# A change to a kernel

A Trainium2 kernel in Tile. Each change is traced through the code before it is run; then its result is given, and at the end why.

## The inputs

From the reference program:

~~~python
D_MODEL = 1024
BATCH = 1
SEQ = 512
DEPTH = 2
S5_WIDTH = D_MODEL // 2
S5_GROUP = 16
S5_GROUPS = S5_WIDTH // S5_GROUP
S5_STATE = 64
DT_MIN = 1e-3
DT_MAX = 1e-1
SB_WIDTH = D_MODEL - S5_WIDTH
SB_HEAD_DIM = 64
SB_HEADS = SB_WIDTH // SB_HEAD_DIM
SB_BLOCK = 128
EVEN_IN = S5_WIDTH + 3 * SB_WIDTH
CONV_WIDTH = D_MODEL
CONV_SIZE = 31
FFN_HIDDEN = 4 * D_MODEL
N_EVEN = (DEPTH + 1) // 2
N_ODD = DEPTH // 2
DEEPNORM_ALPHA = (2 * DEPTH) ** 0.25
DEEPNORM_BETA = (8 * DEPTH) ** -0.25
LN_EPS = 1e-5
kernel_name = "s5_stickbreak_conformer_deepnorm_hybrid"
~~~

The reference program's inputs, by name, type and shape:

~~~text
x: float32 [1, 512, 1024]
ln1_g: float32 [2, 1024]
ln1_b: float32 [2, 1024]
ln2_g: float32 [2, 1024]
ln2_b: float32 [2, 1024]
ffn_w1: float32 [2, 1024, 4096]
ffn_b1: float32 [2, 4096]
ffn_w2: float32 [2, 4096, 1024]
ffn_b2: float32 [2, 1024]
mix_w_in: float32 [1, 1024, 2048]
mix_b_in: float32 [1, 2048]
s5_lambda_re: float32 [1, 32, 64]
s5_lambda_im: float32 [1, 32, 64]
s5_log_dt: float32 [1, 32]
s5_b_re: float32 [1, 32, 64, 16]
s5_b_im: float32 [1, 32, 64, 16]
s5_c_re: float32 [1, 32, 16, 64]
s5_c_im: float32 [1, 32, 16, 64]
s5_d: float32 [1, 512]
s5_w_glu: float32 [1, 512, 1024]
s5_b_glu: float32 [1, 1024]
mix_w_out: float32 [1, 1024, 1024]
mix_b_out: float32 [1, 1024]
conv_w_pw1: float32 [1, 1024, 2048]
conv_b_pw1: float32 [1, 2048]
conv_w_dw: float32 [1, 31, 1024]
conv_b_dw: float32 [1, 1024]
conv_ln_g: float32 [1, 1024]
conv_ln_b: float32 [1, 1024]
conv_w_pw2: float32 [1, 1024, 1024]
conv_b_pw2: float32 [1, 1024]
~~~

## The kernel

This version passes the check below.

~~~python
import math
from contextlib import ExitStack
import concourse.bass as bass
import concourse.tile as tile
from concourse import mybir
from concourse.masks import make_identity
from concourse._compat import with_exitstack
F32 = mybir.dt.float32
F32R = mybir.dt.float32r
I32 = mybir.dt.int32
AF = mybir.ActivationFunctionType
ALU = mybir.AluOpType
PSUM = bass.MemoryType.PSUM
P = 128
T = 512
H = 256
D = 1024
KT = D // P
ALPHA = 4.0 ** 0.25
EPS = 1e-5
MAGIC = 12582912.0
LOG2E = 1.4426950408889634
LN2HI = 0.693359375
LN2LO = -2.12194440e-4
INV2PI = 0.15915494309189535
C1 = 6.28125
C2 = 0.0019350051879882812
C3 = 3.0199159819e-07
TWOPI = 6.2831850
GELU_C = 0.7978845608028654
GELU_A = 0.044715
CONV = 31
PE_TAPS = ((10,) * 6 + (12, 14), (10,) * 6 + (14, 14))
DBUFS = 6
SPLIT_TILES = 2
GLU_FIRST = True
FFN_BLOCKS = ((8, 8, 8, 8), (8, 8, 8, 4, 4))
LEAD = 5
MIX_BUFS = (3, 4, 1, 4, 3)
ORDER = "q0 s0 s1 q1 a0 s2 s3 q2 gelu a1 q3 a2 glu a3".split()
class Weights:
    def __init__(self, tc, ahead):
        self.tc, self.nc, self.ahead = tc, tc.nc, ahead
        self.slots, self.units, self.raw, self.urgent, self.fence = [], [], None, True, None
        self.done, self.got, self.chunk, self.ready = 0, 0, {}, {}
    def add_slots(self, pool, n):
        self.slots += [(pool, len(self.slots) + i) for i in range(n)]
    def prep_to(self, n):
        if self.urgent:
            with self.tc.high_priority():
                self._prep(n)
        else:
            self._prep(n)
    def _prep(self, n):
        nc = self.nc
        while self.done < min(n, len(self.units)):
            key, src, nk, ncol, off, width = self.units[self.done]
            if key not in self.chunk:
                raw = self.raw.tile([P, nk, width], F32, tag="raw", name=f"raw{self.done}", bufs=2)
                nc.sync.dma_start(raw, src)
                self.chunk[key] = raw
            raw = self.chunk[key][:, :, off : off + ncol]
            pool, s = self.slots[self.done % len(self.slots)]
            hi = pool.tile([P, nk, ncol], F32R, tag=f"whi{s}", name=f"whi{self.done}", bufs=1)
            lo = pool.tile([P, nk, ncol], F32R, tag=f"wlo{s}", name=f"wlo{self.done}", bufs=1)
            i0 = nc.scalar.copy(hi, raw).ins
            i1 = nc.vector.tensor_sub(lo, raw, hi.bitcast(F32)).ins
            if self.fence:
                self.tc.add_manual_dep(i0, self.fence[0], NOSYNC, reason="behind the layer norm")
                self.tc.add_manual_dep(i1, self.fence[1], NOSYNC, reason="behind the layer norm")
            self.ready[self.done] = (hi, lo)
            self.done += 1
    def next(self):
        self.prep_to(self.got + 1 + self.ahead)
        r = self.ready.pop(self.got)
        self.got += 1
        return r
def units_of(name, w, k0, nk, cols, width):
    ncol = 1024 // nk
    out = []
    for c in cols:
        base = c // width * width
        src = w[k0 * P : (k0 + nk) * P, base : base + width].rearrange("(k p) n -> p k n", p=P)
        out.append(((name, k0, base), src, nk, ncol, c - base, width))
    return out
SET = {AF.Sin: "trig_and_small", AF.Exp: "natural_log_exp_and_others", AF.Ln: "natural_log_exp_and_others",
       AF.Tanh: "sigmoid_and_others", AF.Sigmoid: "sigmoid_and_others", AF.Silu: "silu_and_others",
       AF.Abs_reciprocal_sqrt: "abs_reciprocal_sqrt_and_small"}
NOSYNC = mybir.DependencyInfo(mybir.DependencyClass.NoSync, mybir.DependencyReason.DATA)
class Act:
    def __init__(self, tc):
        self.tc, self.nc, self.cur, self.load, self.run = tc, tc.nc, None, None, []
    def __call__(self, out, in_, func, **kw):
        want = SET.get(func)
        if want is None:
            return self.nc.scalar.activation(out, in_, func, **kw).ins
        if want != self.cur:
            load = self.nc.scalar.preload_act_table_set(want).ins
            for name in self.run:
                self.tc.add_manual_dep(load, name, NOSYNC, reason="table set")
            self.cur, self.load, self.run = want, load, []
        ins = self.nc.scalar.activation(out, in_, func, **kw).ins
        self.tc.add_manual_dep(ins, self.load.name, NOSYNC, reason="table set")
        self.run.append(ins.name)
@with_exitstack
def kernel_body(ctx: ExitStack, tc: tile.TileContext, a: dict, out: bass.AP):
    nc = tc.nc
    act = Act(tc)
    V, S, G, PE = nc.vector, nc.scalar, nc.gpsimd, nc.tensor
    cst = ctx.enter_context(tc.tile_pool(name="cst", bufs=1))
    pgp = ctx.enter_context(tc.tile_pool(name="pgp", bufs=1))
    def const(shape, name, dt=F32):
        return cst.tile(shape, dt, tag=name, name=name)
    def page(name, dt=F32R):
        return pgp.tile([P, T], dt, tag="pg", name=name, bufs=24)
    X = [const([P, T], f"X{j}") for j in range(KT)]
    ident = const([P, P], "ident")
    make_identity(nc, ident)
    cf = const([P, P], "cf")
    ones = const([P, P], "ones")
    negs = const([P, P], "negs", F32R)
    tri = const([P, P], "tri", F32R)
    V.memset(ones, 1.0 / D)
    V.memset(cf, -1.0)
    V.tensor_copy(negs, cf)
    G.affine_select(cf, cf, pattern=[[-1, P]], compare_op=ALU.is_ge, fill=0.0, base=0, channel_multiplier=1)
    V.tensor_copy(tri, cf)
    cb = const([P, 2], "cb")
    V.memset(cb[:, 0:1], EPS)
    V.memset(cb[:, 1:2], math.pi / 2)
    eps_c, hpi_c = cb[:, 0:1], cb[:, 1:2]
    vecs = ["s5_b_glu", "mix_b_out", "ln1_g", "ln1_b", "ln2_g", "ln2_b", "ffn_b1", "ffn_b2",
            "conv_b_pw1", "conv_b_dw", "conv_ln_g", "conv_ln_b", "conv_b_pw2"]
    vrow, nrow = {}, 0
    for n in vecs:
        vrow[n] = nrow
        nrow += a[n].shape[0] * a[n].shape[1] // P
    PV = const([P, nrow], "PV")
    bq8 = const([P, 4], "bq8")
    PB = const([P, 16], "PB")
    def pv(n, i):
        if n == "mix_b_in":
            return PB[:, i : i + 1]
        return PV[:, vrow[n] + i : vrow[n] + i + 1]
    def split(hi, lo, src, eng=None):
        S.copy(hi, src)
        (eng or V).tensor_sub(lo, src, hi.bitcast(F32))
    def gemm(ps, w, ksl, xs, c0, c1, start=True, stop=True):
        hi, lo = w
        n = len(xs)
        for k in range(n):
            xh, xl = xs[k]
            for i, (u, v) in enumerate(((hi, xh), (hi, xl), (lo, xh))):
                PE.matmul(ps[:, c0:c1], u[:, k, ksl], v[:, c0:c1],
                          start=start and k == 0 and i == 0, stop=stop and k == n - 1 and i == 2)
    wpool = ctx.enter_context(tc.tile_pool(name="mw", bufs=1))
    mix = ExitStack()
    mps = mix.enter_context(tc.tile_pool(name="mps", bufs=2, space=PSUM))
    att = mix.enter_context(tc.tile_pool(name="att", bufs=2))
    s5 = mix.enter_context(tc.tile_pool(name="s5", bufs=1))
    w_in, w_glu, w_out = a["mix_w_in"][0], a["s5_w_glu"][0], a["mix_w_out"][0]
    units = units_of("u", w_in, 0, 8, range(0, 512, 128), 128)
    for o in ORDER:
        if o[0] == "q":
            for s in range(1, 4):
                units += units_of("qkv", w_in, 0, 8, [512 * s + 128 * int(o[1])], 128)
        elif o == "glu":
            for j in range(2):
                units += units_of("glu", w_glu, 0, 4, [256 * j], 256)
                units += units_of("glu", w_glu, 0, 4, [512 + 256 * j], 256)
    units += units_of("mo", w_out, 0, 4, range(0, D, 256), 256)
    def psum(tag, name, bufs):
        return mps.tile([P, T], F32, tag=tag, name=name, bufs=bufs)
    def mm(name):
        return psum("mm", name, MIX_BUFS[0])
    def zz(name):
        return psum("z", name, MIX_BUFS[1])
    def s5ps(name):
        return psum("z", name, MIX_BUFS[1])
    nat = s5.tile([96, P], F32, tag="nat", name="nat")
    V.memset(nat, 0.0)
    brow = s5.tile([16, P], F32, tag="brow", name="brow")
    S.dma_start(nat[0:16, :], a["s5_lambda_re"][0].rearrange("(r g) n -> r (g n)", g=2))
    S.dma_start(nat[16:32, :], a["s5_lambda_im"][0].rearrange("(r g) n -> r (g n)", g=2))
    nsm = s5.tile([96, 34], F32, tag="nsm", name="nsm")
    S.dma_start(nsm[32:48, 0:2], a["s5_log_dt"][0].rearrange("(r g) -> r g", g=2))
    S.dma_start(nsm[64:80, 0:32], a["s5_d"][0].rearrange("(r f) -> r f", f=32))
    S.dma_start(brow, a["mix_b_in"].rearrange("a (r f) -> (a r) f", f=P))
    V.tensor_copy(nat[32:48].rearrange("r (g n) -> r g n", g=2), nsm[32:48, 0:2].unsqueeze(2).broadcast_to([16, 2, 64]))
    V.tensor_copy(nat[64:80].rearrange("r (t f) -> r t f", t=4), nsm[64:80, 0:32].unsqueeze(1).broadcast_to([16, 4, 32]))
    xin = []
    with tc.high_priority():
        for j in range(KT):
            xt = att.tile([P, 4, P], F32, tag=("spt", "wt", "q", "k")[j % 4], name=f"xin{j}", bufs=(MIX_BUFS[3], MIX_BUFS[4], 2, 2)[j % 4])
            nc.sync.dma_start(xt, a["x"][0][:, P * j : P * (j + 1)].rearrange("(b p) f -> p b f", p=P))
            xin.append(xt)
    W = Weights(tc, 2)
    W.add_slots(wpool, 3)
    W.raw, W.units = s5, units
    W._prep(2)
    Braw = s5.tile([P, 2, 16, 16], F32, tag="Braw", name="Braw")
    Craw = [s5.tile([P, 4, P], F32, tag="sp", name=f"Craw{i}", bufs=6) for i in range(2)]
    for i, n in enumerate(("re", "im")):
        nc.sync.dma_start(Braw[:, i], a[f"s5_b_{n}"][0].rearrange("(r g) n q -> (g n) r q", g=2))
        csrc = a[f"s5_c_{n}"][0].rearrange("(i g) p n -> (g p) i n", i=4)
        for h in range(2):
            nc.sync.dma_start(Craw[i][:, :, h * 64 : (h + 1) * 64], csrc)
    rows = s5.tile([P, 2, P], F32, tag="sp", name="rows", bufs=6)
    V.memset(rows, 0.0)
    for n in vecs:
        src = a[n].rearrange("a (r f) -> (a r) f", f=P)
        r0, m = vrow[n], a[n].shape[0] * a[n].shape[1] // P
        done = 0
        while done < m:
            half, at = divmod(r0 + done, P)
            c = min(m - done, P - at)
            nc.sync.dma_start(rows[at : at + c, half, :], src[done : done + c])
            done += c
    parp = zz("parp")
    PE.transpose(parp[:, :96], nat, ident[:96, :96])
    PE.transpose(parp[:, 96:112], brow, ident[:16, :16])
    par = s5.tile([P, 96], F32, tag="par", name="par")
    V.tensor_copy(par, parp[:, :96])
    V.tensor_copy(PB, parp[:, 96:112])
    V.tensor_scalar(bq8, PB[:, 4:8], 0.125, None, op0=ALU.mult)
    xs = []
    for j in range(KT):
        ps = (mm if j % 2 else s5ps)(f"xT{j}")
        for b in range(4):
            last = PE.transpose(ps[:, b * P : (b + 1) * P], xin[j][:, b, :], ident).ins
        xh, xl = page(f"x0h{j}"), page(f"x0l{j}")
        split(xh, xl, ps)
        G.tensor_tensor(X[j], xh.bitcast(F32), xl.bitcast(F32), op=ALU.add)
        xs.append((xh, xl))
    Cd = s5.tile([P, 2, 16, 16], F32, tag="Cd", name="Cd")
    with tc.issue_after(last):
        for i in range(2):
            cp = zz(f"cp{i}")
            for b in range(4):
                PE.transpose(cp[:, b * P : (b + 1) * P], Craw[i][:, b, :], ident)
            cv = cp.rearrange("p (r g q) -> p r g q", g=2, q=16)
            for h in range(2):
                hp = slice(h * 64, h * 64 + 64)
                V.tensor_copy(Cd[hp, i], cv[hp, :, h, :])
    LR, LI, LDT, DD = par[:, 0:16], par[:, 16:32], par[:, 32:48], par[:, 64:80]
    cnt = [0]
    def small(w=16, dt=F32):
        cnt[0] += 1
        return s5.tile([P, w], dt, tag=f"sm{cnt[0]}", name=f"sm{cnt[0]}")
    def ts(o, x, s1, s2, op0, op1):
        V.tensor_scalar(o, x, s1, s2, op0=op0, op1=op1)
        return o
    def tt(o, x, y, op):
        V.tensor_tensor(o, x, y, op=op)
        return o
    def stt(o, x, s, y, op0, op1):
        V.scalar_tensor_tensor(o, x, s, y, op0=op0, op1=op1)
        return o
    def exps(x):
        xc = ts(small(), x, -87.0, 88.0, ALU.max, ALU.min)
        k = ts(small(), xc, LOG2E, MAGIC, ALU.mult, ALU.add)
        ts(k, k, MAGIC, None, ALU.subtract, ALU.bypass)
        r = stt(small(), k, -LN2HI, xc, ALU.mult, ALU.add)
        stt(r, k, -LN2LO, r, ALU.mult, ALU.add)
        s = ts(small(), r, 1.0 / math.factorial(8), None, ALU.mult, ALU.bypass)
        for n in range(7, 0, -1):
            stt(s, s, 1.0 / math.factorial(n), r, ALU.add, ALU.mult)
        ki = ts(small(16, I32), k, 127.0, 8388608.0, ALU.add, ALU.mult)
        p2 = ki.bitcast(F32)
        e = stt(small(), s, 1.0, p2, ALU.add, ALU.mult)
        m = tt(small(), s, p2, ALU.mult)
        em1 = stt(small(), p2, -1.0, m, ALU.add, ALU.add)
        return e, em1
    ts(LR, LR, -1e-4, None, ALU.min, ALU.bypass)
    dt, _ = exps(LDT)
    er, em1 = exps(tt(small(), LR, dt, ALU.mult))
    th = tt(small(), LI, dt, ALU.mult)
    kk = ts(small(), th, INV2PI, MAGIC, ALU.mult, ALU.add)
    ts(kk, kk, MAGIC, None, ALU.subtract, ALU.bypass)
    for c in (C1, C2, C3):
        stt(th, kk, -c, th, ALU.mult, ALU.add)
    sn, cs, ab = small(), small(), small()
    act(sn, th, AF.Sin, scale=0.5)
    act(ab, th, AF.Abs)
    act(cs, ab, AF.Sin, bias=hpi_c, scale=-0.5)
    t1 = tt(small(), er, sn, ALU.mult)
    mi = stt(small(), t1, 2.0, cs, ALU.mult, ALU.mult)
    tt(t1, t1, sn, ALU.mult)
    mr = stt(small(), t1, -2.0, em1, ALU.mult, ALU.add)
    d2, t2 = small(), small()
    tt(d2, LR, LR, ALU.mult)
    tt(t2, LI, LI, ALU.mult)
    tt(d2, d2, t2, ALU.add)
    V.reciprocal(d2, d2)
    cr, ci = small(), small()
    tt(cr, mr, LR, ALU.mult)
    tt(t2, mi, LI, ALU.mult)
    tt(cr, cr, t2, ALU.add)
    tt(cr, cr, d2, ALU.mult)
    tt(ci, mi, LR, ALU.mult)
    tt(t2, mr, LI, ALU.mult)
    tt(ci, ci, t2, ALU.subtract)
    tt(ci, ci, d2, ALU.mult)
    PW = s5.tile([P, 2, 5, 16], F32, tag="PW", name="PW")
    V.memset(PW[:, 0, 0, :], 1.0)
    V.memset(PW[:, 1, 0, :], 0.0)
    ts(PW[:, 0, 1, :], mr, 1.0, None, ALU.add, ALU.bypass)
    V.tensor_copy(PW[:, 1, 1, :], mi)
    def cmul(oR, oI, xR, xI, yR, yI, shape):
        m = [s5.tile(shape, F32, tag=f"cm{len(shape)}{i}", name="cm") for i in range(2)]
        tt(m[0], xR, yR, ALU.mult)
        tt(m[1], xI, yI, ALU.mult)
        oR(m[0], m[1])
        tt(m[0], xR, yI, ALU.mult)
        tt(m[1], xI, yR, ALU.mult)
        oI(m[0], m[1])
    def sub_to(o):
        return lambda x, y: tt(o, x, y, ALU.subtract)
    def add_to(o):
        return lambda x, y: tt(o, x, y, ALU.add)
    for k in (2, 3, 4):
        h = 1 if k < 4 else 2
        cmul(sub_to(PW[:, 0, k, :]), add_to(PW[:, 1, k, :]), PW[:, 0, k - h, :], PW[:, 1, k - h, :],
             PW[:, 0, h, :], PW[:, 1, h, :], [P, 16])
    EE = s5.tile([P, 2, 4, 16], F32, tag="EE", name="EE")
    crb, cib = cr.unsqueeze(1).broadcast_to([P, 4, 16]), ci.unsqueeze(1).broadcast_to([P, 4, 16])
    def rev(o, op):
        def f(x, y):
            for k in range(4):
                tt(o[:, 3 - k, :], x[:, k, :], y[:, k, :], op)
        return f
    cmul(rev(EE[:, 0], ALU.subtract), rev(EE[:, 1], ALU.add), PW[:, 0, 0:4, :], PW[:, 1, 0:4, :], crb, cib, [P, 4, 16])
    r4, u4, uh, ul = small(), small(), small(), small()
    tt(r4, er, er, ALU.mult)
    tt(r4, r4, r4, ALU.mult)
    ts(u4, th, 4.0 * INV2PI, None, ALU.mult, ALU.bypass)
    ts(kk, u4, MAGIC, MAGIC, ALU.add, ALU.subtract)
    tt(u4, u4, kk, ALU.subtract)
    ts(uh, u4, 4096.0, MAGIC, ALU.mult, ALU.add)
    ts(uh, uh, MAGIC, 1.0 / 4096.0, ALU.subtract, ALU.mult)
    tt(ul, u4, uh, ALU.subtract)
    cii = s5.tile([P, P], I32, tag="cii", name="cii")
    G.iota(cii, pattern=[[1, P]], base=0, channel_multiplier=0)
    cix = s5.tile([P, P], F32, tag="cix", name="cix")
    V.tensor_copy(cix, cii)
    def q4(x, q):
        return x[:, 4 * q : 4 * q + 4]
    def spage(name, tag="sp", bufs=6):
        return s5.tile([P, 4, P], F32, tag=tag, name=name, bufs=bufs)
    tabs = []
    for q in range(4):
        fa, fb, fr = spage(f"fa{q}"), spage(f"fb{q}"), spage(f"fr{q}")
        cb4 = cix.unsqueeze(1).broadcast_to([P, 4, P])
        V.tensor_tensor(fa, cb4, q4(uh, q).unsqueeze(2).broadcast_to([P, 4, P]), op=ALU.mult)
        V.tensor_tensor(fb, cb4, q4(ul, q).unsqueeze(2).broadcast_to([P, 4, P]), op=ALU.mult)
        ts(fr, fa, MAGIC, MAGIC, ALU.add, ALU.subtract)
        V.tensor_tensor(fa, fa, fr, op=ALU.subtract)
        V.tensor_tensor(fa, fa, fb, op=ALU.add)
        ts(fr, fa, MAGIC, MAGIC, ALU.add, ALU.subtract)
        V.tensor_tensor(fa, fa, fr, op=ALU.subtract)
        tc_, ts_ = spage(f"tc{q}", "tabc", 4), spage(f"ts{q}", "tabs", 4)
        act(ts_, fa, AF.Sin, scale=TWOPI)
        act(fb, fa, AF.Abs)
        act(tc_, fb, AF.Sin, bias=hpi_c, scale=-TWOPI)
        tabs.append((tc_, ts_))
    Gx = s5.tile([P, 2, 4, 4, 2, 16], F32, tag="Gx", name="Gx")
    Cx = s5.tile([P, 2, 4, 5, 2, 16], F32, tag="Cx", name="Cx")
    Tx = s5.tile([P, 4, P], F32, tag="Tx", name="Tx")
    Sx = s5.tile([P, 2, 4, P], F32, tag="Sx", name="Sx")
    for t_ in (Gx, Cx, Tx, Sx):
        V.memset(t_, 0.0)
    U = s5.tile([P, 16, P], F32, tag="U", name="U")
    vv = []
    def halves(o, op, neg=False):
        def f(x, y):
            for h in range(2):
                hp = slice(h * 64, h * 64 + 64)
                dst = o[hp, :, :, h, :]
                if neg:
                    stt(dst, x[hp], -1.0, y[hp], ALU.mult, op)
                else:
                    tt(dst, x[hp], y[hp], op)
        return f
    def s5_quarter(q):
        bR, bI = (q4(Braw[:, i], q).unsqueeze(2).broadcast_to([P, 4, 4, 16]) for i in range(2))
        eR, eI = (EE[:, i, :, 4 * q : 4 * q + 4].rearrange("p t r -> p r t").unsqueeze(3).broadcast_to([P, 4, 4, 16])
                  for i in range(2))
        cmul(halves(Gx[:, 0], ALU.subtract), halves(Gx[:, 1], ALU.add), eR, eI, bR, bI, [P, 4, 4, 16])
        cR, cI = (q4(Cd[:, i], q).unsqueeze(2).broadcast_to([P, 4, 5, 16]) for i in range(2))
        pR, pI = (PW[:, i, :, 4 * q : 4 * q + 4].rearrange("p t r -> p r t").unsqueeze(3).broadcast_to([P, 4, 5, 16])
                  for i in range(2))
        cmul(halves(Cx[:, 0], ALU.subtract), halves(Cx[:, 1], ALU.subtract, True), pR, pI, cR, cI, [P, 4, 5, 16])
        gt = []
        for i in range(2):
            gp = s5ps(f"gp{q}{i}")
            for r in range(4):
                PE.transpose(gp[:, r * P : (r + 1) * P], Gx[:, i, r].rearrange("p t g q -> p (t g q)"), ident)
            g_ = spage(f"gt{q}{i}", f"gt{i}", 1)
            S.copy(g_, gp.rearrange("p (r c) -> p r c", r=4))
            gt.append(g_)
        tp = s5ps(f"tp{q}")
        for r in range(4):
            for t in range(4):
                for i in range(2):
                    PE.matmul(tp[32 * t : 32 * t + 32, r * P + 32 * t : (r + 1) * P],
                              Gx[:, i, r, 3].rearrange("p g q -> p (g q)"),
                              Cx[:, i, r, 0 : 4 - t].rearrange("p t g q -> p (t g q)"),
                              start=i == 0, stop=i == 1, tile_position=(0, 32 * t))
        tpv = tp.rearrange("p (r c) -> p r c", r=4)
        for t in range(4):
            pp = slice(32 * t, 32 * t + 32)
            V.tensor_copy(Tx[pp, :, 32 * t :], tpv[pp, :, 32 * t :])
        co, si = tabs[q]
        vR, vI = s5ps(f"vR{q}"), s5ps(f"vI{q}")
        for r in range(4):
            PE.matmul(vR[:, r * P : (r + 1) * P], gt[0][:, r], U[:, 4 * q + r], start=True, stop=True)
        for r in range(4):
            PE.matmul(vI[:, r * P : (r + 1) * P], gt[1][:, r], U[:, 4 * q + r], start=True, stop=True)
        vRv, vIv = (x.rearrange("p (r c) -> p r c", r=4) for x in (vR, vI))
        m1, m2, m3, m4 = (spage(f"m{k}{q}") for k in range(4))
        tt(m1, vRv, co, ALU.mult)
        tt(m4, vRv, si, ALU.mult)
        tt(m2, vIv, si, ALU.mult)
        tt(m3, vIv, co, ALU.mult)
        G.tensor_tensor(m1, m1, m2, op=ALU.add)
        G.tensor_tensor(m3, m3, m4, op=ALU.subtract)
        for r in range(4):
            rb = r4[:, 4 * q + r : 4 * q + r + 1].broadcast_to([P, P])
            V.tensor_tensor_scan(m2[:, r], rb, m1[:, r], 0.0, op0=ALU.mult, op1=ALU.add)
            V.tensor_tensor_scan(m4[:, r], rb, m3[:, r], 0.0, op0=ALU.mult, op1=ALU.add)
        n1, n2 = spage(f"n1{q}"), spage(f"n2{q}")
        tt(m1, m2, co, ALU.mult)
        G.tensor_tensor(n1, m4, si, op=ALU.mult)
        tt(m3, m4, co, ALU.mult)
        G.tensor_tensor(n2, m2, si, op=ALU.mult)
        tt(Sx[:, 0, :, 1:], m1[:, :, : P - 1], n1[:, :, : P - 1], ALU.subtract)
        tt(Sx[:, 1, :, 1:], m3[:, :, : P - 1], n2[:, :, : P - 1], ALU.add)
        yp = s5ps(f"yp{q}")
        for r in range(4):
            o = yp[:, r * P : (r + 1) * P]
            PE.matmul(o, Tx[:, r], U[:, 4 * q + r], start=True, stop=False)
            for i in range(2):
                PE.matmul(o, Cx[:, i, r, 1:5].rearrange("p t g q -> p (t g q)"), Sx[:, i, r], start=False, stop=i == 1)
        for r in range(4):
            stt(U[:, 4 * q + r], U[:, 4 * q + r], DD[:, 4 * q + r : 4 * q + r + 1], yp[:, r * P : (r + 1) * P], ALU.mult, ALU.add)
        vv.append(U[:, 4 * q : 4 * q + 4])
    def in_proj(tile_i, name):
        w = W.next()
        ps = mm(name)
        gemm(ps, w, slice(0, P), xs, 0, T)
        return ps, pv("mix_b_in", tile_i)
    u0 = mm("u0")
    gemm(u0, W.next(), slice(0, P), xs, 0, T)
    Ud = [tc.dram_tile([P, T], F32, name=f"Ud{j}") for j in range(4)]
    for j in range(4):
        ps, b = in_proj(j, f"u{j}") if j else (u0, pv("mix_b_in", 0))
        up = att.tile([P, T], F32, tag="wt", name=f"ue{j}", bufs=MIX_BUFS[4])
        act(up.rearrange("p (t c) -> p c t", t=4), ps.rearrange("p (c t) -> p c t", t=4), AF.Identity, bias=b)
        nc.sync.dma_start(Ud[j], up)
        for t in range(4):
            nc.sync.dma_start(U[32 * t : 32 * t + 32, 4 * j : 4 * j + 4, :],
                              Ud[j].rearrange("(r f) (t c) -> t f r c", r=4, t=4)[t])
    pvp = zz("pvp")
    for i in range(2):
        PE.transpose(pvp[:, i * P : (i + 1) * P], rows[:, i, :], ident)
    V.tensor_copy(PV, pvp[:, :nrow])
    def qkv(p):
        r = []
        for s, n in enumerate("qkv"):
            ps, b = in_proj(4 + 4 * s + p, f"{n}{p}")
            t_ = att.tile([P, T], F32, tag=n, name=f"{n}{p}")
            if s == 0:
                act(t_, ps, AF.Identity, bias=bq8[:, p : p + 1], scale=0.125)
            else:
                act(t_, ps, AF.Identity, bias=b)
            r.append(t_)
        return r
    cat = [None] * KT
    def attention(p, q_, k_, v_):
        vps = zz(f"vt{p}")
        for b in range(4):
            PE.transpose(vps[:, b * P : (b + 1) * P], v_[:, b * P : (b + 1) * P], ident)
        vt = att.tile([P, 4, P], F32, tag="vt", name=f"vt{p}")
        V.tensor_copy(vt, vps.rearrange("p (b c) -> p b c", b=4))
        av = psum("av", f"av{p}", MIX_BUFS[2])
        for h in range(2):
            R = slice(64 * h, 64 * h + 64)
            sps = {}
            for kb in range(3, -1, -1):
                N, c0, nm = T - P * kb, P * kb, f"{p}{h}{kb}"
                z = zz(f"z{nm}")
                PE.matmul(z[:, :N], k_[R, c0 : c0 + P], q_[R, c0:], start=True, stop=True)
                sp = att.tile([P, T], F32, tag="spt", name=f"sp{nm}", bufs=MIX_BUFS[3])[:, :N]
                act(sp, z[:, :N], AF.Abs)
                act(sp, sp, AF.Exp, scale=-1.0)
                act(sp, sp, AF.Ln, bias=1.0)
                stt(sp, z[:, :N], 0.0, sp, ALU.max, ALU.add)
                G.affine_select(sp[:, :P], sp[:, :P], pattern=[[1, P]], compare_op=ALU.is_gt, fill=0.0,
                                base=0, channel_multiplier=-1)
                hi = att.tile([P, N], F32R, tag=f"sh{kb}", name=f"sh{nm}", bufs=1)
                lo = att.tile([P, N], F32R, tag=f"sl{kb}", name=f"sl{nm}", bufs=1)
                V.tensor_copy(hi, sp)
                V.tensor_sub(lo, sp, hi.bitcast(F32))
                sps[kb] = (hi, lo)
                for k2 in range(3, kb - 1, -1):
                    for i in range(2):
                        PE.matmul(z[:, P * (k2 - kb) : N], tri if k2 == kb else negs, sps[k2][i],
                                  start=False, stop=k2 == kb and i == 1, skip_group_check=True)
                w_ = att.tile([P, T], F32, tag="wt", name=f"w{nm}", bufs=MIX_BUFS[4])[:, :N]
                act(w_, z[:, :N], AF.Exp)
                G.affine_select(w_[:, :P], w_[:, :P], pattern=[[1, P]], compare_op=ALU.is_gt, fill=0.0,
                                base=0, channel_multiplier=-1)
                PE.matmul(av[R, c0:], vt[:, kb, R], w_, start=kb == 3, stop=kb == 0, skip_group_check=True)
        ch, cl = page(f"ch{p}"), page(f"cl{p}")
        split(ch, cl, av)
        cat[4 + p] = (ch, cl)
    ys = []
    def gelu():
        Yd = [tc.dram_tile([P, T], F32, name=f"Yd{j}") for j in range(4)]
        for q in range(4):
            g1 = spage(f"g1{q}")
            act(g1, vv[q], AF.Square)
            ts(g1, g1, GELU_A, 1.0, ALU.mult, ALU.add)
            tt(g1, g1, vv[q], ALU.mult)
            act(g1, g1, AF.Tanh, scale=GELU_C)
            stt(g1, g1, 1.0, vv[q], ALU.add, ALU.mult)
            for t in range(4):
                nc.sync.dma_start(Yd[q].rearrange("(r f) (t c) -> t f r c", r=4, t=4)[t], g1[32 * t : 32 * t + 32])
            yf = att.tile([P, T], F32, tag="wt", name=f"yf{q}", bufs=MIX_BUFS[4])
            nc.sync.dma_start(yf, Yd[q])
            yh, yl = page(f"yh{q}"), page(f"yl{q}")
            act(yh, yf, AF.Copy, scale=0.5)
            stt(yl, yf, 0.5, yh.bitcast(F32), ALU.mult, ALU.subtract)
            ys.append((yh, yl))
    def glu():
        for j in range(2):
            wv, wg = W.next(), W.next()
            for i in range(2):
                m, sl = 2 * j + i, slice(i * P, (i + 1) * P)
                pg_, pv_ = mm(f"gg{m}"), mm(f"gv{m}")
                gemm(pg_, wg, sl, ys, 0, T)
                gemm(pv_, wv, sl, ys, 0, T)
                sg = spage(f"sg{m}").rearrange("p r c -> p (r c)")
                act(sg, pg_, AF.Sigmoid, bias=pv("s5_b_glu", 4 + m))
                o = spage(f"go{m}").rearrange("p r c -> p (r c)")
                stt(sg, pv_, pv("s5_b_glu", m), sg, ALU.add, ALU.mult)
                V.tensor_copy(o.rearrange("p (c t) -> p t c", t=4), sg.rearrange("p (t c) -> p t c", t=4))
                ch, cl = page(f"gh{m}"), page(f"gl{m}")
                split(ch, cl, o)
                cat[m] = (ch, cl)
    hq = {}
    for o in ORDER:
        if o[0] == "q":
            hq[o[1]] = qkv(int(o[1]))
        elif o[0] == "a":
            attention(int(o[1]), *hq[o[1]])
        elif o[0] == "s":
            s5_quarter(int(o[1]))
        elif o == "gelu":
            gelu()
        else:
            glu()
    def accum(nps, xk, name, ncol, first=True, cols=((0, T),)):
        nj = ncol // P
        ws = []
        for c0, c1 in cols:
            for j in range(KT):
                if len(ws) <= j // nj:
                    ws.append(W.next())
                ps = nps(f"ac{name}{c0}{j}")
                gemm(ps, ws[j // nj], slice((j % nj) * P, (j % nj + 1) * P), xk, c0, c1)
                x = X[j][:, c0:c1]
                if first:
                    stt(x, x, ALPHA, ps[:, c0:c1], ALU.mult, ALU.add)
                else:
                    tt(x, x, ps[:, c0:c1], ALU.add)
    accum(mm, cat[0:4], "mo", 256)
    mix.close()
    wp2 = ctx.enter_context(tc.tile_pool(name="w2", bufs=1))
    hid = ctx.enter_context(tc.tile_pool(name="hid", bufs=1))
    nps_ = ctx.enter_context(tc.tile_pool(name="nps", bufs=6, space=PSUM))
    sps_ = ctx.enter_context(tc.tile_pool(name="stp", bufs=2, space=PSUM))
    HALVES = ((0, H), (H, T))
    PAD = CONV - 1
    def nps(name):
        return nps_.tile([P, T], F32, tag="n", name=name)
    def stp(name):
        return sps_.tile([P, T], F32, tag="st", name=name)
    def hpage(name, dt=F32R, w=T):
        return hid.tile([P, PAD + T + 2], dt, tag="hid", name=name, bufs=16)[:, :w]
    def tmp(name, dt=F32):
        return hid.tile([P, T], dt, tag="tmp", name=name, bufs=8)
    def new_x(name):
        return [(page(f"{name}h{j}"), page(f"{name}l{j}")) for j in range(KT)]
    units = units_of("mo", w_out, 4, 4, range(0, D, 256), 512)
    for layer in range(2):
        if layer:
            for j in range(0, D, 128):
                units += units_of("pw1", a["conv_w_pw1"][0], 0, 8, [j], 256)
                units += units_of("pw1", a["conv_w_pw1"][0], 0, 8, [D + j], 256)
            units += units_of("pw2", a["conv_w_pw2"][0], 0, 8, range(0, D, 128), 256)
        k0 = 0
        for nb in FFN_BLOCKS[layer]:
            units += units_of(f"f1{layer}", a["ffn_w1"][layer], 0, 8, range(k0 * P, (k0 + nb) * P, 128), 256)
            if layer == 0:
                units += units_of("f20", a["ffn_w2"][0], k0, nb, range(0, D, 1024 // nb), 256 if nb == 8 else 512)
            else:
                for c in (0, 512):
                    for k in range(k0, k0 + nb, 2):
                        units += units_of("f21", a["ffn_w2"][1], k, 2, [c], 512)
            k0 += nb
    W.add_slots(wp2, 5)
    W.raw, W.urgent, W.ahead = wp2, False, 5
    W.units += units
    class LN:
        def __init__(self, name):
            self.n, self.s = name, {}
        def add(self, j, ys, c0, c1):
            if j == 1:
                self.s[c0] = tmp(f"s{self.n}{c0}")[:, c0:c1]
            if j:
                G.tensor_tensor(self.s[c0], ys[0][:, c0:c1] if j == 1 else self.s[c0], ys[j][:, c0:c1], op=ALU.add)
        def colmean(self, src, c0, c1, nm):
            ps = stp(f"{nm}p{self.n}{c0}")[:, c0:c1]
            PE.matmul(ps, ones, src, start=True, stop=True)
            return ps
        def norm(self, ys, c0, c1):
            mu = self.colmean(self.s[c0], c0, c1, "m")
            q = None
            for j, y in enumerate(ys):
                tt(y[:, c0:c1], y[:, c0:c1], mu, ALU.subtract)
                sq = tmp(f"sq{self.n}{c0}{j}")[:, c0:c1]
                act(sq, y[:, c0:c1], AF.Square)
                if q is not None:
                    (G if j < 5 else V).tensor_tensor(q, q, sq, op=ALU.add)
                q = q if q is not None else sq
            var = self.colmean(q, c0, c1, "v")
            r, t_ = tmp(f"r{self.n}{c0}")[:, c0:c1], tmp(f"t{self.n}{c0}")[:, c0:c1]
            rsqrt(r, t_, var)
            return r
    def rsqrt(r, t_, var):
        act(r, var, AF.Abs_reciprocal_sqrt, bias=eps_c)
        stt(t_, var, EPS, r, ALU.add, ALU.mult)
        tt(t_, t_, r, ALU.mult)
        stt(r, t_, -3.0, r, ALU.add, ALU.mult)
    def ln_to_x(ln, c0, c1, g, b, xs):
        r = ln.norm(X, c0, c1)
        for j in range(KT):
            y, (xh, xl) = X[j][:, c0:c1], (t_[:, c0:c1] for t_ in xs[j])
            stt(y, y, pv(g[0], g[1] + j), r, ALU.mult, ALU.mult)
            bj = pv(b[0], b[1] + j)
            la = act(xh, y, AF.Identity, bias=bj)
            lv = V.scalar_tensor_tensor(xl, y, bj, xh.bitcast(F32), op0=ALU.add, op1=ALU.subtract).ins
        W.fence = (la.name, lv.name)
    def res_bias(name, b, nxt):
        o = const([P, KT], name)
        stt(o, PV[:, vrow[b[0]] + b[1] : vrow[b[0]] + b[1] + KT], ALPHA,
            PV[:, vrow[nxt[0]] + nxt[1] : vrow[nxt[0]] + nxt[1] + KT], ALU.mult, ALU.add)
        return o
    def tail(nps, xk, ln, bias):
        n = len(xk)
        nj = KT // n
        ws = [W.next() for _ in range(n)]
        for c0, c1 in HALVES:
            for j in range(KT):
                ps = nps(f"tl{ln.n}{c0}{j}")
                gemm(ps, ws[j // nj], slice((j % nj) * P, (j % nj + 1) * P), xk, c0, c1)
                if bias is None:
                    tt(X[j][:, c0:c1], ps[:, c0:c1], X[j][:, c0:c1], ALU.add)
                else:
                    stt(X[j][:, c0:c1], ps[:, c0:c1], bias[:, j : j + 1], X[j][:, c0:c1], ALU.add, ALU.add)
                ln.add(j, X, c0, c1)
            yield c0, c1
    def lead(n, xs, name):
        held = [(W.next(), nps(f"{name}{i}")) for i in range(n)]
        for c0, c1 in HALVES:
            for w, ps in held:
                gemm(ps, w, slice(0, P), xs, c0, c1)
        W.fence = None
        return [ps for _, ps in held]
    def ffn1(layer, bi, k0, nb, xs, fps):
        first = lead(LEAD, xs, f"fl{layer}") if k0 == 0 else []
        hs = []
        for i in range(nb):
            m = k0 + i
            if i < len(first):
                ps = first[i]
            else:
                ps = fps(f"f{layer}{m}")
                gemm(ps, W.next(), slice(0, P), xs, 0, T)
            r = tmp(f"fr{layer}{m}")
            act(r, ps, AF.Relu, bias=pv("ffn_b1", 32 * layer + m))
            tt(r, r, r, ALU.mult)
            pg_ = page if (i < 4) == (bi % 2 == 0) else hpage
            hh, hl = pg_(f"hh{layer}{m}"), pg_(f"hl{layer}{m}")
            split(hh, hl, r)
            hs.append((hh, hl))
        return hs
    rb = [const([P, KT], "rb0"), res_bias("rb1", ("ln1_b", 0), ("ffn_b2", 0)), res_bias("rb2", ("ln2_b", 0), ("conv_b_pw2", 0))]
    for n in ("ln1_g", "ln2_g", "conv_ln_g"):
        c = PV[:, vrow[n] : vrow[n] + a[n].shape[0] * KT]
        ts(c, c, -0.5, None, ALU.mult, ALU.bypass)
    V.tensor_copy(rb[0], PV[:, vrow["mix_b_out"] : vrow["mix_b_out"] + KT])
    ln, xs = LN("a"), None
    for c0, c1 in tail(nps, cat[4:8], ln, rb[0]):
        xs = xs or new_x("x1")
        ln_to_x(ln, c0, c1, ("ln1_g", 0), ("ln1_b", 0), xs)
    k0 = 0
    for bi, nb in enumerate(FFN_BLOCKS[0]):
        hs = ffn1(0, bi, k0, nb, xs, nps)
        if bi < len(FFN_BLOCKS[0]) - 1:
            accum(nps, hs, f"f0{bi}", 1024 // nb, bi == 0)
        k0 += nb
    ln, xs = LN("b"), None
    for c0, c1 in tail(nps, hs, ln, rb[1]):
        xs = xs or new_x("x2")
        ln_to_x(ln, c0, c1, ("ln2_g", 0), ("ln2_b", 0), xs)
    wdw = hid.tile([P, KT, CONV], F32, tag="wdw", name="wdw")
    for f in range(2):
        wn = tmp(f"wn{f}")[:CONV]
        nc.sync.dma_start(wn, a["conv_w_dw"][0][:, f * T : (f + 1) * T])
        ps = stp(f"wd{f}")
        for i in range(4):
            PE.transpose(ps[:, i * 32 : i * 32 + CONV], wn[:, i * P : (i + 1) * P], ident[:CONV, :CONV])
        V.tensor_copy(wdw[:, 4 * f : 4 * f + 4, :], ps[:, :P].rearrange("p (i t) -> p i t", t=32)[:, :, :CONV])
    wdh = hid.tile([P, KT, CONV], F32R, tag="wdh", name="wdh")
    wdl = hid.tile([P, KT, CONV], F32, tag="wdl", name="wdl")
    V.tensor_copy(wdh, wdw)
    V.tensor_sub(wdl, wdw, wdh.bitcast(F32))
    acc = [None] * KT
    hps = [None] * KT
    cps = [None] * KT
    first = lead(4, xs, "pl")
    def glu_tile(j, c0=0, c1=T):
        if c0 == 0:
            if j < 2:
                ps[j] = first[2 * j : 2 * j + 2]
            else:
                ws[j], ps[j] = (W.next(), W.next()), (nps(f"pv{j}"), nps(f"pg{j}"))
            hps[j] = hpage(f"hp{j}", F32, PAD + T), hpage(f"hph{j}", F32R, PAD + T), hpage(f"hpl{j}", F32R, PAD + T)
        vps, gps = ps[j]
        if j >= 2:
            gemm(vps, ws[j][0], slice(0, P), xs, c0, c1)
            gemm(gps, ws[j][1], slice(0, P), xs, c0, c1)
        sg = tmp(f"csg{j}{c0}")
        act(sg[:, c0:c1], gps[:, c0:c1], AF.Sigmoid, bias=pv("conv_b_pw1", 8 + j))
        hp, hh, hl = hps[j]
        p0 = PAD + c0 if c0 else 0
        if c0 == 0:
            V.memset(hp[:, :PAD], 0.0)
        stt(hp[:, PAD + c0 : PAD + c1], vps[:, c0:c1], pv("conv_b_pw1", j), sg[:, c0:c1], ALU.add, ALU.mult)
        split(hh[:, p0 : PAD + c1], hl[:, p0 : PAD + c1], hp[:, p0 : PAD + c1])
    def taps_pe(j, c0=0, c1=T):
        _, hh, hl = hps[j]
        if c0 == 0:
            cps[j] = nps(f"cv{j}")
        n = PE_TAPS[c0 > 0][j]
        for t in range(n):
            dh = hid.tile([P, P], F32R, tag="dh", name=f"dh{j}{t}", bufs=DBUFS)
            dl = hid.tile([P, P], F32R, tag="dl", name=f"dl{j}{t}", bufs=DBUFS)
            act(dh, ident, AF.Copy, scale=wdh.bitcast(F32)[:, j, t : t + 1])
            act(dl, ident, AF.Copy, scale=wdl[:, j, t : t + 1])
            for i, (u, v) in enumerate(((dh, hh), (dh, hl), (dl, hh))):
                PE.matmul(cps[j][:, c0:c1], u, v[:, t + c0 : t + c1], start=t == 0 and i == 0, stop=t == n - 1 and i == 2)
    def taps_dve(j, c0=0, c1=T):
        hp = hps[j][0]
        if c0 == 0:
            acc[j] = page(f"cy{j}", F32), hpage(f"cz{j}", F32)
        y, z = (x[:, c0:c1] for x in acc[j])
        t = CONV - 1
        act(y, hp[:, t + c0 : t + c1], AF.Identity, bias=pv("conv_b_dw", j), scale=wdw[:, j, t : t + 1])
        t = CONV - 2
        act(z, hp[:, t + c0 : t + c1], AF.Copy, scale=wdw[:, j, t : t + 1])
        for i, t in enumerate(range(CONV - 3, PE_TAPS[c0 > 0][j] - 1, -1)):
            o = (y, z)[i % 2]
            stt(o, hp[:, t + c0 : t + c1], wdw[:, j, t : t + 1], o, ALU.mult, ALU.add)
        tt(y, y, z, ALU.add)
        tt(y, y, cps[j][:, c0:c1], ALU.add)
    ln = LN("c")
    n = KT - SPLIT_TILES
    cs_, ws, ps = None, [None] * KT, [None] * KT
    glu_tile(0)
    glu_tile(1)
    taps_pe(0)
    for j in range(n):
        if j + 2 < KT:
            glu_tile(j + 2, 0, T if j + 2 < n else H)
        if j + 1 < n:
            taps_pe(j + 1)
        taps_dve(j)
        for c0, c1 in HALVES:
            ln.add(j, [x and x[0] for x in acc], c0, c1)
    for c0, c1 in HALVES:
        for j in range(n, KT):
            taps_pe(j, c0, c1)
        for j in range(n, KT):
            taps_dve(j, c0, c1)
            ln.add(j, [x and x[0] for x in acc], c0, c1)
        if c0 == 0 and GLU_FIRST:
            for j in range(n, KT):
                glu_tile(j, H, T)
        ys = [x[0] for x in acc]
        r = ln.norm(ys, c0, c1)
        if c0 == 0 and not GLU_FIRST:
            for j in range(n, KT):
                glu_tile(j, H, T)
        cs_ = cs_ or new_x("cs")
        for j in range(KT):
            y = ys[j][:, c0:c1]
            tt(y, y, r, ALU.mult)
            act(y, y, AF.Silu, bias=pv("conv_ln_b", j), scale=pv("conv_ln_g", j))
            split(cs_[j][0][:, c0:c1], cs_[j][1][:, c0:c1], y)
    for j in range(KT):
        act(X[j], X[j], AF.Identity, bias=rb[2][:, j : j + 1], scale=ALPHA)
    ln, xs = LN("d"), None
    for c0, c1 in tail(nps, cs_, ln, None):
        xs = xs or new_x("x3")
        ln_to_x(ln, c0, c1, ("ln1_g", 8), ("ln1_b", 8), xs)
    XT = [None] * KT
    def residual():
        for j in range(KT):
            G.tensor_tensor(X[j], xs[j][0].bitcast(F32), xs[j][1].bitcast(F32), op=ALU.add)
            act(X[j], X[j], AF.Identity, bias=pv("ffn_b2", 8 + j), scale=ALPHA)
        for f in range(2):
            pss = [nps(f"xt{b}{f}") for b in range(4)]
            for b in range(4):
                for i in range(4):
                    PE.transpose(pss[b][:, i * P : (i + 1) * P], X[4 * f + i][:, b * P : (b + 1) * P], ident)
            for b in range(4):
                XT[2 * b + f] = X[4 * f + b]
                S.copy(X[4 * f + b], pss[b])
    def ffn2_tok(ps, hs, b, ws, f):
        nk = len(hs)
        for k in range(nk):
            hh, hl = (t_[:, b * P : (b + 1) * P] for t_ in hs[k])
            wh, wl = (t_[:, k % 2, :] for t_ in ws[k // 2])
            for i, (u, v) in enumerate(((hh, wh), (hl, wh), (hh, wl))):
                PE.matmul(ps, u, v, start=k == 0 and i == 0, stop=k == nk - 1 and i == 2)
    k0 = 0
    for bi, nb in enumerate(FFN_BLOCKS[1]):
        hs = ffn1(1, bi, k0, nb, xs, stp)
        if bi == 0:
            residual()
        if bi < len(FFN_BLOCKS[1]) - 1:
            for f in range(2):
                pss = [nps(f"g{bi}{f}{b}") for b in range(4)]
                for k in range(0, nb, 2):
                    wh, wl = W.next()
                    for b in range(4):
                        for kk in range(2):
                            hh, hl = (t_[:, b * P : (b + 1) * P] for t_ in hs[k + kk])
                            for i, (u, v) in enumerate(((hh, wh), (hl, wh), (hh, wl))):
                                PE.matmul(pss[b], u, v[:, kk, :], start=k + kk == 0 and i == 0,
                                          stop=k + kk == nb - 1 and i == 2)
                for b in range(4):
                    tt(XT[2 * b + f], XT[2 * b + f], pss[b], ALU.add)
        k0 += nb
    gb = []
    for i, n in enumerate(("ln2_g", "ln2_b")):
        for f in range(2):
            t_ = page(f"gb{i}{f}", F32)
            nc.sync.dma_start(t_, a[n][1:2, f * T : (f + 1) * T].broadcast_to([P, T]))
            gb.append(t_)
    ws = [[W.next() for _ in range(2)] for _ in range(2)]
    for b in range(4):
        st = hid.tile([P, 2, 6], F32, tag="bst", name=f"bst{b}", bufs=2)
        mv = hid.tile([P, 4], F32, tag="bmv", name=f"bmv{b}", bufs=2)
        for f in range(2):
            ps = nps(f"h{b}{f}")
            ffn2_tok(ps, hs, b, ws[f], f)
            tt(XT[2 * b + f], XT[2 * b + f], ps, ALU.add)
            V.bn_stats(st[:, f, :], XT[2 * b + f])
        V.bn_aggr(mv[:, 0:2], st)
        r, t_ = mv[:, 2:3], mv[:, 3:4]
        rsqrt(r, t_, mv[:, 1:2])
        ts(r, r, -0.5, None, ALU.mult, ALU.bypass)
        for f in range(2):
            y = XT[2 * b + f]
            ts(y, y, mv[:, 0:1], r, ALU.subtract, ALU.mult)
            tt(y, y, gb[f], ALU.mult)
            (G if f else V).tensor_tensor(y, y, gb[2 + f], op=ALU.add)
            nc.sync.dma_start(out[0][b * P : (b + 1) * P, T * f : T * (f + 1)], y)
_INS = ["x", "ln1_g", "ln1_b", "ln2_g", "ln2_b", "ffn_w1", "ffn_b1", "ffn_w2", "ffn_b2", "mix_w_in", "mix_b_in",
        "s5_lambda_re", "s5_lambda_im", "s5_log_dt", "s5_b_re", "s5_b_im", "s5_c_re", "s5_c_im", "s5_d", "s5_w_glu",
        "s5_b_glu", "mix_w_out", "mix_b_out", "conv_w_pw1", "conv_b_pw1", "conv_w_dw", "conv_b_dw", "conv_ln_g",
        "conv_ln_b", "conv_w_pw2", "conv_b_pw2"]
def kernel(**inputs):
    import numpy as _np
    import concourse.bacc as _bacc
    import concourse.tile as _tile
    from concourse import mybir as _mybir
    from concourse.bass_utils import run_bass_kernel_spmd as _run
    nc = _bacc.Bacc("TRN2", target_bir_lowering=False, num_devices=1)
    arrays, args = {}, {}
    for name in _INS:
        v = _np.ascontiguousarray(inputs[name])
        arrays[f"in_{name}_dram"] = v
        args[name] = nc.dram_tensor(f"in_{name}_dram", v.shape, _mybir.dt.from_np(v.dtype), kind="ExternalInput").ap()
    o = nc.dram_tensor("out_0_dram", (1, 512, 1024), _mybir.dt.float32, kind="ExternalOutput").ap()
    with _tile.TileContext(nc) as tc:
        kernel_body(tc, args, o)
    r = _run(nc, [arrays], core_ids=[0])
    return r.results[0]["out_0_dram"]
~~~

## The check

Each version is built for the chip and then run in the instruction-level simulator with its race detector on. The run must end, and the outputs must be finite and agree with the reference within bounds. A version can fail by a data race, a semaphore race, a deadlock, NaN or inf, wrong values, a read of memory that it has not written, or a refusal by the build. The simulator fills memory that was never written with NaN and refuses most reads of bytes that still belong to an earlier tile. Tile gives a tile its slot at its first write; tiles of one tag take their slots in the order in which the code first writes them, while other ready work may be reordered; a deadlock over slots is found when the kernel is built. The race detector takes semaphore waits and drains, with what follows from them, as order. Queue order serves between TensorE's matmuls and transposes, except in the row-tile case below; on another engine it does not order a compute instruction's write after an earlier compute instruction's read, whatever the distance. It also counts as data races, when nothing orders them, two engines on one PSUM bank and 32-partition quadrant, reads included; two matmuls from different row tiles of one tiling mode into one bank and quadrant; and two Pool instructions in which different Q7 cores both read or both write the same 16 partitions, the cores being counted from each operand's start partition. A wait on an engine's compute instruction covers its earlier compute instructions. Most reads of SBUF or PSUM bytes last written under another tensor's name are refused, padding included.

## Change 1, to the kernel above

~~~diff
--- before.py
+++ after.py
@@ -36,7 +36,8 @@
 GLU_FIRST = True
 FFN_BLOCKS = ((8, 8, 8, 8), (8, 8, 8, 4, 4))
 LEAD = 5
-MIX_BUFS = (3, 4, 1, 4, 3)
+ATT = "sB0 sC sA0 wB0 wA0 sB1 wC wB1 sA1 wA1"
+MIX_BUFS = (3, 4, 1, 3, 3)
 ORDER = "q0 s0 s1 q1 a0 s2 s3 q2 gelu a1 q3 a2 glu a3".split()
 class Weights:
     def __init__(self, tc, ahead):
@@ -483,34 +484,53 @@
         vt = att.tile([P, 4, P], F32, tag="vt", name=f"vt{p}")
         V.tensor_copy(vt, vps.rearrange("p (b c) -> p b c", b=4))
         av = psum("av", f"av{p}", MIX_BUFS[2])
-        for h in range(2):
-            R = slice(64 * h, 64 * h + 64)
-            sps = {}
-            for kb in range(3, -1, -1):
-                N, c0, nm = T - P * kb, P * kb, f"{p}{h}{kb}"
-                z = zz(f"z{nm}")
-                PE.matmul(z[:, :N], k_[R, c0 : c0 + P], q_[R, c0:], start=True, stop=True)
-                sp = att.tile([P, T], F32, tag="spt", name=f"sp{nm}", bufs=MIX_BUFS[3])[:, :N]
-                act(sp, z[:, :N], AF.Abs)
-                act(sp, sp, AF.Exp, scale=-1.0)
-                act(sp, sp, AF.Ln, bias=1.0)
-                stt(sp, z[:, :N], 0.0, sp, ALU.max, ALU.add)
-                G.affine_select(sp[:, :P], sp[:, :P], pattern=[[1, P]], compare_op=ALU.is_gt, fill=0.0,
-                                base=0, channel_multiplier=-1)
-                hi = att.tile([P, N], F32R, tag=f"sh{kb}", name=f"sh{nm}", bufs=1)
-                lo = att.tile([P, N], F32R, tag=f"sl{kb}", name=f"sl{nm}", bufs=1)
-                V.tensor_copy(hi, sp)
-                V.tensor_sub(lo, sp, hi.bitcast(F32))
-                sps[kb] = (hi, lo)
+        groups = {"B0": ((0, 1, 0), (0, 3, 384)), "C": ((0, 2, 0), (1, 2, 256)), "A0": ((0, 0, 0),),
+                  "B1": ((1, 1, 0), (1, 3, 384)), "A1": ((1, 0, 0),)}
+        at = {(h, kb): (g, o) for g, bl in groups.items() for h, kb, o in bl}
+        diag = {"A": slice(0, 1), "B": slice(0, 4, 3), "C": slice(0, 4, 2)}
+        zs, sps, summed = {}, {}, [0, 0]
+        def mask(x, g):
+            x = x.rearrange("p (b c) -> p b c", c=P)[:, diag[g[0]], :]
+            G.affine_select(x, x, pattern=[[0, x.shape[1]], [1, P]], compare_op=ALU.is_gt, fill=0.0,
+                            base=0, channel_multiplier=-1)
+        def scores(g):
+            z = zs[g] = zz(f"z{p}{g}")
+            for h, kb, o in groups[g]:
+                R = slice(64 * h, 64 * h + 64)
+                ins = PE.matmul(z[:, o : o + T - P * kb], k_[R, P * kb : P * kb + P], q_[R, P * kb :], start=o == 0,
+                                stop=True, skip_group_check=True).ins
+                if o:
+                    tc.add_manual_dep(ins, opened, NOSYNC, reason="the bank's first product")
+                opened = ins.name
+            sp = att.tile([P, T], F32, tag="spt", name=f"sp{p}{g}", bufs=MIX_BUFS[3])
+            act(sp, z, AF.Abs)
+            act(sp, sp, AF.Exp, scale=-1.0)
+            act(sp, sp, AF.Ln, bias=1.0)
+            stt(sp, z, 0.0, sp, ALU.max, ALU.add)
+            mask(sp, g)
+            hi = att.tile([P, T], F32R, tag=f"sh{g[0]}", name=f"sh{p}{g}", bufs=1)
+            lo = att.tile([P, T], F32R, tag=f"sl{g[0]}", name=f"sl{p}{g}", bufs=1)
+            V.tensor_copy(hi, sp)
+            V.tensor_sub(lo, sp, hi.bitcast(F32))
+            sps[g] = (hi, lo)
+        def weigh(g):
+            for h, kb, o in groups[g]:
                 for k2 in range(3, kb - 1, -1):
+                    g2, o2 = at[h, k2]
+                    n = T - P * k2
                     for i in range(2):
-                        PE.matmul(z[:, P * (k2 - kb) : N], tri if k2 == kb else negs, sps[k2][i],
-                                  start=False, stop=k2 == kb and i == 1, skip_group_check=True)
-                w_ = att.tile([P, T], F32, tag="wt", name=f"w{nm}", bufs=MIX_BUFS[4])[:, :N]
-                act(w_, z[:, :N], AF.Exp)
-                G.affine_select(w_[:, :P], w_[:, :P], pattern=[[1, P]], compare_op=ALU.is_gt, fill=0.0,
-                                base=0, channel_multiplier=-1)
-                PE.matmul(av[R, c0:], vt[:, kb, R], w_, start=kb == 3, stop=kb == 0, skip_group_check=True)
+                        PE.matmul(zs[g][:, o + P * (k2 - kb) : o + P * (k2 - kb) + n], tri if k2 == kb else negs,
+                                  sps[g2][i][:, o2 : o2 + n], start=False, stop=k2 == kb and i == 1, skip_group_check=True)
+            w_ = att.tile([P, T], F32, tag="wt", name=f"w{p}{g}", bufs=MIX_BUFS[4])
+            act(w_, zs[g], AF.Exp)
+            mask(w_, g)
+            for h, kb, o in groups[g]:
+                R = slice(64 * h, 64 * h + 64)
+                summed[h] += 1
+                PE.matmul(av[R, P * kb :], vt[:, kb, R], w_[:, o : o + T - P * kb], start=summed[h] == 1,
+                          stop=summed[h] == 4, skip_group_check=True)
+        for x in ATT.split():
+            (scores if x[0] == "s" else weigh)(x[1:])
         ch, cl = page(f"ch{p}"), page(f"cl{p}")
         split(ch, cl, av)
         cat[4 + p] = (ch, cl)
~~~

### Trace

1. The diff, hunk by hunk.
- Hunk 1: adds the order string `ATT`; `MIX_BUFS[3]` goes from 4 to 3. That constant is the `bufs` of tag "spt", shared by `xin0`, `xin4` and the `sp` tiles.
- Hunk 2a: `groups`, `at`, `diag` pack the eight (head, key block) score blocks into five [128, 512] PSUM tiles of tag "z" (4 slots). `mask` selects on a strided view.
- Hunk 2b: `scores` writes one or two matmuls into `z`, then `sp`, and `hi`/`lo` under new tags shA, shB, shC, slA, slB, slC with `bufs=1`, each [P, 512].
- Hunk 2c: `weigh` accumulates into `zs[g]`, forms `w_` (tag "wt", 3 slots) and sums into `av`.

2. Column layout. Block width is `T - P*kb`. B: kb=1 at 0:384, kb=3 at 384:512. C: head 0 kb=2 at 0:256, head 1 kb=2 at 256:512. A: kb=0 at 0:512. Every tile is written over all 512 columns before `act(sp, z, AF.Abs)` reads the whole of it, so no unwritten PSUM is read. Diagonal blocks: B `slice(0, 4, 3)` gives blocks 0 and 3 (columns 0 and 384); C `slice(0, 4, 2)` gives 0 and 2 (columns 0 and 256); A gives block 0. These match the offsets `o`. The pattern `[[0, 2], [1, P]]` repeats the same triangle on both blocks. `opened` is only read when `o` is nonzero, after the first trip has set it.

3. Slots of tag "z", with `vps` first. `vps` is freed by the copy into `vt`. Order: B0, C, A0 are taken (3 live); wB0 frees B0, wA0 frees A0; B1 is taken; wC frees C; wB1 frees B1; A1. At most three z tiles plus a draining `vps`: 4 slots suffice. Banks: 3 + 4 + 1 = 8, as the constants give.

4. Single-slot tags shB/slB. `sB1` writes the slot that B0's `hi`/`lo` held. Who still reads B0's? Head 0 blocks k2=3 and k2=1 live in B0. They are read by wB0, wA0 and, since head 0 kb=2 sits in C, by wC: `for k2 in range(3, kb - 1, -1)` gives k2=3, `at[0, 3] = ("B0", 384)`, so wC reads `sps["B0"]`. wC also handles (1, 2, 256), whose k2=3 is `at[1, 3] = ("B1", 384)`, so wC reads `sps["B1"]` too.

5. Is that a cycle? `hi` of B0 and `hi` of B1 both have tag `f"sh{g[0]}"` = "shB", `bufs=1`. B1's first write, `V.tensor_copy(hi, sp)` in sB1, needs the slot, and the slot is released only after every reader of B0's `hi` is done. wC's matmuls, as traced:
- h=0, k2=3: into `zs["C"][:, 128:256]`, reading B0 hi, B0 lo.
- h=0, k2=2: into 0:256, reading C hi, lo.
- h=1, k2=3: into 384:512, reading B1 hi, lo.
- h=1, k2=2: into 256:512, reading C.
The B0 readers need `zs["C"]` (written in sC, read by its Abs and `stt`) and B0's tiles. None of that depends on sB1. Tile may reorder ready work, so the h=0 matmuls can be placed before B1's `hi` write, release the slot, and the h=1 matmuls follow. The sB1 score matmuls need only a z slot (step 3). No cycle is forced. wB1 and wA1 read B1 afterwards with no later B tile in this call; the next call's B0 waits on wA1 only.

6. shA/slA: A0 is read only by wA0, long before sA1. shC: read by wB0 (k2=2), wA0, wC, wB1, wA1, all written by sC earlier. "spt" at 3 slots: `xin0`, `xin4` need two, and each `sp` is freed by its `tensor_sub`. "wt": each `w_` is freed by its `av` matmuls. SBUF: old sh/sl widths 1280 floats × 2 tags × 4 B = 10240 B; new 3 × 2 × 2048 = 12288 B, up 2048 B; spt drops 2048 B. Net zero.

7. Written bits in `z`. The first matmul has `start=True` and clears the bits of the bank on all four quadrants (128 output partitions). The second has `start=False`, finds its columns clear, overwrites and sets them. The Trainium skill, PSUM — Partial Sum Buffer, gives this as a working idiom when columns are disjoint, which step 2 shows. The later `start=False` matmuls add onto the scores. The manual edge keeps the starting product first.

8. Written bits in `av`. Head 0 sums: wB0 kb=1 (`summed` 1, start, columns 128:512), kb=3 (adds at 384:512), wA0 kb=0 (0:128 clear, overwritten; rest added), wC kb=2 (stop). Head 1: wC kb=2 (start, 256:512, quadrants 2–3 only), wB1 kb=1, kb=3, wA1 kb=0. Each later matmul overlaps the starting one's columns, so the start stays first. Head 1's start clears only partitions 64–127 and leaves head 0's partial sums alone. Values follow.

9. Neighbours on TensorE in `scores`. Each product contracts over `R`, 64 partitions: head 0 reads `k_[0:64]`, `q_[0:64]`, head 1 reads `k_[64:128]`, `q_[64:128]`. The Trainium skill, TensorE: Matmul & The Clock Gate, says the row position of the tile comes from the operands' start partition, so head 0 runs in row tile 0 and head 1 in row tile 64, both K=64, M=128. Groups B0, B1, A0, A1 hold one head each: same row tile, queue order serves. Group C holds `(0, 2, 0), (1, 2, 256)`:
- first: `z[:, 0:256]`, `k_[0:64, 256:384]`, `q_[0:64, 256:]`;
- second: `z[:, 256:512]`, `k_[64:128, 256:384]`, `q_[64:128, 256:]`.
Both write the same tile, one 2 KiB bank, all four quadrants.

10. What orders them? The only link that the code itself adds is `tc.add_manual_dep(ins, opened, NOSYNC, reason="the bank's first product")`. `NOSYNC` is `DependencyClass.NoSync`: it fixes the issue order and carries no semaphore. The columns are disjoint, and between two TensorE instructions Tile gives queue order only. The second matmul's waits on `q_` and `k_` are waits on ScalarE writes that precede both and do not cover the first matmul. The Trainium skill, PSUM — Partial Sum Buffer, says different row tiles must not access one bank at once, software must synchronise them, and disjoint columns do not help. The check counts exactly this: two matmuls from different row tiles of one tiling mode into one bank and quadrant. In the old code each head had its own `z` tile, hence its own bank while live. The pair is unordered on every schedule.

11. Remaining places. The `weigh` matmuls use `tri`/`negs` with K=128, and they wait on `hi`/`lo`, which follow the reads of `z`. The `av` matmuls are K=128 column tiles on different quadrants. Both Pool operands of `mask` start at partition 0, so each core keeps its own 16 partitions.

12. Weighing. The shB reuse (steps 4–5) could stall the build only if Tile held wC's head-0 matmuls behind sB1; the printed dependencies do not force that. The row-tile conflict in group C is certain and comes at sC of the first attention call, p=0. The forecast is a data race on the PSUM bank of `z0C`.

Verdict before the run: it fails with a data race (chance of passing: 6 in 100).

### Result

The version failed with a data race.

~~~text
PsumBankConflict: PSUM bank conflict (core 0): PE WRITE(z0C_1117) and the earlier PE WRITE(z0C_1117) both use PSUM bank 2, partitions 0-31, and nothing orders them: the earlier instruction is PE instruction #400 and engine PE is only synchronized with PE instructions through #368. PSUM collision: two Tensor Engine matmuls from different row tiles (stationary operands at SBUF partitions 0 and 64, tiling mode 64x128) write the same PSUM bank quadrant (partitions 0-127 and 0-127) without ordering. The PE array runs different row tiles of one tiling mode concurrently; on trn2 this is NRT error 1004 (PSUM_COLLISION) at 4 or more fp32 columns per matmul and silently wrong sums at 1-2 columns.
Prior Instruction I-1118 :  PE Matmult wait:S[DVE_49]>=244 out=[dt.float32@z0C_1117_set:[[512, 128], [1, 256]]] in=[dt.float32@q0_680_set+256:[[512, 64], [1, 256]], dt.float32@k0_713_set+256:[[512, 64], [1, 128]]] start_tensor_calc=True stop_tensor_calc=True tile_size=(64, 128) tile_position=(0, 0) 
Current Instruction I-1119 :  PE Matmult out=[dt.float32@z0C_1117_set+256:[[512, 128], [1, 256]]] in=[dt.float32@q0_680_set+33024:[[512, 64], [1, 256]], dt.float32@k0_713_set+33024:[[512, 64], [1, 128]]] start_tensor_calc=False stop_tensor_calc=True tile_size=(64, 128) tile_position=(64, 0)  update:S[PE_49]+=3
~~~

## Trying a fix

Steps 9 and 10 found it: I-1118 and I-1119 are group C's two products into `z0C`, stationary operands at partitions 0 and 64, mode 64x128, bank 2. The NOSYNC edge adds no wait. A repair must order them by semaphore; an Abs between them, reading that bank, does.

~~~diff
--- before.py
+++ after.py
@@ -496,4 +496,5 @@
         def scores(g):
             z = zs[g] = zz(f"z{p}{g}")
+            sp = att.tile([P, T], F32, tag="spt", name=f"sp{p}{g}", bufs=MIX_BUFS[3])
             for h, kb, o in groups[g]:
                 R = slice(64 * h, 64 * h + 64)
@@ -503,6 +504,6 @@
                     tc.add_manual_dep(ins, opened, NOSYNC, reason="the bank's first product")
                 opened = ins.name
-            sp = att.tile([P, T], F32, tag="spt", name=f"sp{p}{g}", bufs=MIX_BUFS[3])
-            act(sp, z, AF.Abs)
+                n = T - P * kb
+                act(sp[:, o : o + n], z[:, o : o + n], AF.Abs)
             act(sp, sp, AF.Exp, scale=-1.0)
             act(sp, sp, AF.Ln, bias=1.0)
~~~

The first Abs waits for the first product, and Tile serialises two engines on one bank of a tile, so the second product waits for that Abs, as `cps` halves already do against VectorE. No tile or byte is added. The new risk is that the second product now also needs an "spt" slot, but each is freed by an earlier `tensor_sub`. A later fault hidden behind this one, such as the shB reuse, remains possible but less likely. Chance of passing: 86 in 100.

The patched version passed the check.

The run confirms the cure: the pair no longer conflicts and the outputs agree; the patched version was not run on a chip. "A repair must order them by semaphore" is too strong: separate PSUM tiles would also do. Not every "spt" slot is "freed by an earlier `tensor_sub`": transposes free those of `xin0` and `xin4`. The split adds more order than needed in B0 and B1, where both products come from one row tile and queue order serves.

## Why change 1 failed

The message's rule decides: different row tiles of one tiling mode run concurrently and may not write one bank quadrant unordered. Before the change each score product had its own `z` tile, so two live products never shared a bank.

The hazard is real on a chip: at 256 columns per matmul, the message gives error 1004 (not run on a chip).

The trace in hindsight. The forecast was right, and steps 9 and 10 decided it. The reason in step 11 is too wide: in `wA0` the k2=3 matmuls write A0's `z` and read B0's `hi` and `lo`, which do not follow the reads of A0's `z`; Tile's own wait on those reads orders them. Step 5 ends with "the next call's B0 waits on wA1 only", but wC and wB1 read B1's `hi` and `lo` too; a wait on the last of these readers in the TensorE queue covers the others. The patched version keeps `ATT` and the single shB slot and passed, so the reuse in step 5 forces no deadlock. It also keeps the shared C tile and the sums into `av`, so its outputs bear out the written bits of steps 7 and 8.

To carry over. When a change packs several matmul outputs into one PSUM tile, compare the start partitions of each product's operands: K=64 products from partitions 0 and 64 are different row tiles, and where both are in one tiling mode and would write one bank and quadrant they need separate PSUM tiles, a semaphore wait or an explicit drain. Disjoint columns and a `NoSync` edge do not order them.
